# A change to a kernel

A Trainium2 kernel in Tile. Each change is traced through the code before it is run; then its result is given, and at the end why.

## The inputs

From the reference program:

~~~python
D_MODEL = 2048
BATCH = 1
SEQ = 512
DEPTH = 1
MIX_WIDTH = D_MODEL
ATTN_HEADS = 8
HEAD_DIM = 128
ATTN_WIDTH = ATTN_HEADS * HEAD_DIM
LRU_HEADS = 8
LRU_WIDTH = MIX_WIDTH - ATTN_WIDTH
LRU_BLOCK = LRU_WIDTH // LRU_HEADS
CONV_WIDTH = 4
LRU_C = 8.0
D_FF = 4 * D_MODEL
Q_BLOCK = 128
N_MOD = 6
IN_COLS = 3 * ATTN_WIDTH + 2 * LRU_WIDTH
EPS = 1e-6
kernel_name = "hymba_stickbreak_rglru_sqrelu_adaln"
_drawn_inputs = setup_inputs
def setup_inputs(seed: int = 0) -> dict:
    key = jax.random.key(seed)
    ks = jax.random.split(key, 24)
    f32 = jnp.float32
    nrm = lambda k, shape, s: jax.random.normal(k, shape, f32) * s
    u = jax.random.uniform(ks[11], (DEPTH, LRU_WIDTH), f32, 0.9, 0.999)
    a_base = u ** (1.0 / LRU_C)
    lru_lambda = jnp.log(a_base) - jnp.log1p(-a_base)
    return {
        "x": nrm(ks[0], (BATCH, SEQ, D_MODEL), 1.0),
        "c": nrm(ks[1], (BATCH, D_MODEL), 1.0),
        "w_ada": nrm(ks[2], (DEPTH, D_MODEL, N_MOD * D_MODEL), 0.5 * D_MODEL ** -0.5),
        "b_ada": nrm(ks[3], (DEPTH, N_MOD * D_MODEL), 0.02),
        "g_norm_mix": 1.0 + nrm(ks[4], (DEPTH, D_MODEL), 0.02),
        "w_in": nrm(ks[5], (DEPTH, D_MODEL, IN_COLS), D_MODEL ** -0.5),
        "w_conv": nrm(ks[6], (DEPTH, CONV_WIDTH, LRU_WIDTH), CONV_WIDTH ** -0.5),
        "b_conv": nrm(ks[7], (DEPTH, LRU_WIDTH), 0.02),
        "w_rg_a": nrm(ks[8], (DEPTH, LRU_HEADS, LRU_BLOCK, LRU_BLOCK), LRU_BLOCK ** -0.5),
        "b_rg_a": nrm(ks[9], (DEPTH, LRU_WIDTH), 0.02),
        "w_rg_x": nrm(ks[10], (DEPTH, LRU_HEADS, LRU_BLOCK, LRU_BLOCK), LRU_BLOCK ** -0.5),
        "b_rg_x": nrm(ks[12], (DEPTH, LRU_WIDTH), 0.02),
        "lru_lambda": lru_lambda,
        "g_attn_out": 1.0 + nrm(ks[13], (DEPTH, ATTN_WIDTH), 0.02),
        "g_lru_out": 1.0 + nrm(ks[14], (DEPTH, LRU_WIDTH), 0.02),
        "w_out": nrm(ks[15], (DEPTH, MIX_WIDTH, D_MODEL), MIX_WIDTH ** -0.5),
        "g_norm_mlp": 1.0 + nrm(ks[16], (DEPTH, D_MODEL), 0.02),
        "w_mlp_in": nrm(ks[17], (DEPTH, D_MODEL, D_FF), D_MODEL ** -0.5),
        "w_mlp_out": nrm(ks[18], (DEPTH, D_FF, D_MODEL), D_FF ** -0.5),
        "g_norm_final": 1.0 + nrm(ks[19], (D_MODEL,), 0.02),
    }
def setup_inputs(seed=0):
    import zlib
    import numpy as np
    out = dict(_drawn_inputs(seed))
    spreads = {}
    factors = {'g_norm_mix': 8.0,
     'b_conv': 4.353,
     'b_rg_a': 37.388,
     'b_rg_x': 30.725,
     'g_attn_out': 105.027,
     'g_lru_out': 111.875,
     'g_norm_mlp': 17.925,
     'g_norm_final': 24.5}
    for name, (base, spread) in spreads.items():
        noise = np.random.default_rng([zlib.crc32(name.encode()), seed]).standard_normal(out[name].shape)
        drawn = base * np.exp(spread * noise) if base else spread * noise
        out[name] = __import__('jax').numpy.asarray(drawn.astype(out[name].dtype))
    for name, factor in factors.items():
        out[name] = (out[name] * factor).astype(out[name].dtype)
    return out
~~~

## The kernel

This version passes the check below. Parts that the changes do not touch are left out, as marked.

~~~python
import itertools
import math
from contextlib import ExitStack
import concourse.bass as bass
import concourse.tile as tile
from concourse import bass_isa
from concourse import mybir
from concourse._compat import with_exitstack
F32 = mybir.dt.float32
F32R = mybir.dt.float32r
AF = mybir.ActivationFunctionType
ALU = mybir.AluOpType
PSUM = bass.MemoryType.PSUM
P = 128
S = 512
D = 2048
NK = D // P
HEADS = 8
AW = 1024
DFF = 8192
EPS = 1e-6
QSCALE = 128.0 ** -0.5
C_BADA = 0
C_GMIX = 96
C_GMLP = 112
C_GFIN = 128
C_GATT = 144
C_GLRU = 152
C_CONV = 160
C_BCONV = 192
C_BRA = 200
C_BRX = 208
C_LAM = 216
NPK = 224
SH1, SC1, GT1, SH2, SC2, GT2 = range(6)
URGENT = 150
EVAC = 88
PAD, SHIFT = 8, 16
BUFS = {"cb": 2, "a": 64, "ga": 2, "n": 5}
COLS = {
# ... lines 41 to 43 left out
STAGES = {
# ... lines 45 to 49 left out
BANKS = ["mm"] * 4 + ["z"] * 3 + ["o"]
BANKS2 = ["o"] + ["z"] * 3 + ["mm"] * 4
PBUFS = {"mm": 4, "z": 3, "o": 1}
# ... lines 53 to 66 left out
):
    nc = tc.nc
    sp = ctx.enter_context(tc.tile_pool(name="sp", bufs=1))
    region = {}
    pools, split_tag = {}, itertools.cycle(["w4"] * 4 + ["w5"])
    def stage(name):
        side, tags = STAGES[name]
        for tag in [t for t, (_, _, s) in pools.items() if s == side]:
            del pools[tag]
        region[side].close()
        pool = region[side].enter_context(tc.tile_pool(name=name, bufs=1, reuse_waits="tile", side=side))
        for tag, bufs in tags.items():
            pools[tag] = pool, bufs, side
            new(tag)
    pp = ctx.enter_context(tc.tile_pool(name="pp", bufs=1, space=PSUM))
    dp = ctx.enter_context(tc.tile_pool(name="dp", bufs=1, space=bass.MemoryType.DRAM))
    count = [0]
    def T(tag, dt=F32, cols=None):
        return new(next(split_tag) if tag == "w4" else tag, dt, cols)
    def new(tag, dt=F32, cols=None):
        count[0] += 1
        pool, bufs = (sp, BUFS[tag]) if tag in BUFS else pools[tag][:2]
        return pool.tile([P, cols or COLS[tag]], dt, tag=tag, name=f"{tag}_{count[0]}", bufs=bufs)
    def bank(tag):
        count[0] += 1
        return pp.tile([P, S], F32, tag=tag, name=f"ps_{tag}_{count[0]}", bufs=PBUFS[tag])
    def const(cols, name, dt=F32):
        return sp.tile([P, cols], dt, tag=name, name=name)
    act = nc.scalar.activation
    stt = nc.vector.scalar_tensor_tensor
    tt = nc.vector.tensor_tensor
    mm = nc.tensor.matmul
    def f32(ap):
        return ap.bitcast(F32)
    def low(out, full, high):
        tt(out=out, in0=full, in1=f32(high), op=ALU.subtract)
    def split(full, tag):
        h = T(tag, F32R)
        act(h, full, AF.Copy)
        lo = T(tag, F32R)
        low(lo, full, h)
        return h, lo
    vec = const(NPK, "vec")
    ones, ntri, nones_r = const(P, "ones"), const(P, "ntri", F32R), const(P, "nones_r", F32R)
    top = ctx.enter_context(tc.tile_pool(name="top", bufs=1, side="right"))
    cmask, eps, gm2 = const(P, "cmask"), const(1, "eps"), const(NK, "gm2")
    nspl, spe, shb = const(HEADS, "nspl"), const(HEADS, "spe"), const(2 * HEADS, "shb")
    mods, gm1, spl = (top.tile([P, n], F32, tag=t, name=t) for n, t in ((96, "mods"), (NK, "gm1"), (HEADS, "spl")))
# ... lines 115 to 123 left out
    def col(base, j):
        return vec[:, base + j : base + j + 1]
# ... lines 126 to 149 left out
    def later(ins):
        return tc.keep_in_program_order(ins)
    def mod(m, j):
        return mods[:, m * NK + j : m * NK + j + 1]
    class Rows:
        def __init__(self, *ms):
            self.todo = [(m * NK + j, q) for m in ms for j in range(NK) for q in range(2)]
            self.tiles = {}
        def load(self, n, tags):
            queue = nc.sync if tags is MID else nc.sync if tags is LATE else nc.sync
            for _ in range(n):
                if self.todo and tags:
                    i, q = self.todo.pop(0)
                    t = T(next(tags))[:, :1024]
                    later(queue.dma_start(t, w_adaT[i * P : (i + 1) * P, q * 1024 : (q + 1) * 1024]))
                    self.tiles[i, q] = t
# ... lines 166 to 186 left out
    MID = itertools.cycle(["x"])
    LATE = itertools.cycle(["x", "tt"])
    tags2 = [MID]
    def weights(src, tag=None, urgent=URGENT, pin=False):
        n = src.shape[-1] if len(src.shape) == 2 else src.shape[1] * src.shape[2]
        with tc.high_priority(offset=urgent):
# ... lines 193 to 205 left out
    class Half:
        def __init__(self, ap, tok):
            self.ap, self.tok = ap, tok
        def __getitem__(self, at):
            assert at[1] == self.tok
            return self.ap
    def mm3(out, wh, wl, ah, al, start, stop, pin=False, **kw):
        first = mm(out, wh, ah, start=start, stop=False, **kw)
        if pin:
            later(first)
        mm(out, wh, al, start=False, stop=False, **kw)
        mm(out, wl, ah, start=False, stop=stop, **kw)
    def blk(o):
        return slice(o * P, (o + 1) * P)
    class Lane:
        def __init__(self):
            self.queue, self.wait = [], 0.0
        def add(self, *gens):
            self.queue += gens
        def next(self):
            if not self.queue:
                return False
            try:
                self.wait += next(self.queue[0]) or 0.0
            except StopIteration:
                self.queue.pop(0)
            return True
        def run(self, dt):
            self.wait -= dt
            while self.wait <= 1e-6 and self.next():
                pass
            if not self.queue:
                self.wait = max(self.wait, 0.0)
        def drain(self):
            while self.next():
                pass
            self.wait = 0.0
    bg, bgl, bg2 = Lane(), Lane(), Lane()
    def tick(dt=1.0):
        for lane in (bg, bgl, bg2):
            lane.run(dt)
    def ending(load, step, ks, done, dt=0.5):
        w = [load(k) for k in ks]
        for o in range(4):
            for k, w_ in zip(ks, w):
                step(k, w_, [o])
            done(o)
            tick(dt)
    def group(banks, ks, src, operand, done, begun=(0, None)):
        def step(k, w, os=range(4)):
            for o in os:
                mm3(banks[o], w[0][:, blk(o)], w[1][:, blk(o)], *operand(k), k == ks[0], k == ks[-1])
        for i, k in enumerate(ks[:-2]):
            if i == begun[0] and begun[1]:
                begun[1]()
            step(k, weights(src(k)))
            tick()
        ending(lambda k: weights(src(k)), step, ks[-2:], done)
    def rnorm(*args):
        return list(rnorm_steps(*args))[1]
    def rnorm_steps(accs, n, ptag, tok=slice(0, S), r=None):
        m = T("n")[:, tok]
        if ptag is None:
# ... lines 269 to 284 left out
        tt(out=m, in0=m, in1=r, op=ALU.mult)
        stt(out=m, in0=m, scalar=-0.5, in1=r, op0=ALU.mult, op1=ALU.mult)
        stt(out=r, in0=m, scalar=1.5, in1=r, op0=ALU.add, op1=ALU.mult)
        yield r_
    def add_square(acc, src, tmp, first):
        if first:
            act(acc, src, AF.Square)
        else:
            act(tmp, src, AF.Square)
            tt(out=acc, in0=acc, in1=tmp, op=ALU.add)
    XR, XG = 3 * AW, 4 * AW
    acc = T("n")
    xs, xhl, hT = {}, {}, {}
    def load_x(k):
        xs[k] = T("a")
        with tc.high_priority(offset=XPRI):
            ins = nc.sync.dma_start(xs[k], xT[blk(k), :])
            if k == 0:
                later(ins)
        add_square(acc, xs[k], T("n"), k == 0)
    def prep1(k, tags):
        rows.row(SC1, k, tags)
        g = gm1[:, k : k + 1]
        stt(out=g, in0=mod(SC1, k), scalar=1.0, in1=col(C_GMIX, k), op0=ALU.add, op1=ALU.mult)
        h, lo = T("a", F32R), T("a", F32R)
        act(h, xs[k], AF.Copy, scale=g)
        stt(out=lo, in0=xs[k], scalar=g, in1=f32(h), op0=ALU.mult, op1=ALU.subtract)
        xhl[k] = h, lo
    def prep2(k):
        rows.row(SH1, k, EARLY)
        t = xs[k]
        stt(out=t, in0=t, scalar=gm1[:, k : k + 1], in1=r1, op0=ALU.mult, op1=ALU.mult)
        h, lo = T("a", F32R), T("a", F32R)
        act(h, t, AF.Identity, bias=mod(SH1, k))
        stt(out=lo, in0=t, scalar=mod(SH1, k), in1=f32(h), op0=ALU.add, op1=ALU.subtract)
        hT[k] = (h, lo)
    def copy(i, out, src):
        if i % 2:
            act(out, src, AF.Copy)
        else:
            nc.vector.tensor_copy(out, src)
    AHEAD, XPRI = 3, 42
    def weights1(k, halves=(0, 1)):
        return [weights(w_in[blk(k), XR + i * 512 : XR + (i + 1) * 512], tag="a", urgent=min(k * 28, URGENT), pin=True) for i in halves]
    RPRI = 250
    EARLY = itertools.cycle(["x", "tt"] * 3 + ["x"])
# ... lines 331 to 370 left out
    def src_v(k, h0, n):
        return w_in[blk(k), 2 * AW + h0 * P : 2 * AW + (h0 + n) * P]
    def qk_evac(bs, h0, os=range(4)):
        for b in os:
            h, lo = T("a", F32R), T("a", F32R)
            s = QSCALE if b < 2 else 1.0
            with tc.high_priority(offset=EVAC):
                act(h, bs[b], AF.Copy, scale=s)
                stt(out=lo, in0=bs[b], scalar=s, in1=f32(h), op0=ALU.mult, op1=ALU.subtract)
            qk[(b // 2, h0 + b % 2)] = (h, lo)
    def v_mm(bs, w, k, os=range(4)):
        (ah, al), (wh, wl) = hT[k], w
        for b in os:
            mm(bs[b], ah[:, blk(b)], wh, start=k == 0, stop=False)
            mm(bs[b], al[:, blk(b)], wh, start=False, stop=False)
            mm(bs[b], ah[:, blk(b)], wl, start=False, stop=k == NK - 1)
    v_tiles = {}
    def v_evac(bs, h0, os=range(4)):
# ... lines 389 to 411 left out
    def qk_group(h0, begun=(0, None)):
        bs = [bank("mm") for _ in range(4)]
        group(bs, range(NK), lambda k: src_qk[blk(k), :, h0 * P : (h0 + 2) * P], lambda k: hT[k], lambda o: qk_evac(bs, h0, [o]), begun)
    def v_group(h0):
        bs = [bank("mm") for _ in range(4)]
        load, step = lambda k: weights(src_v(k, h0, 4)), lambda k, w, os: v_mm(bs, w, k, os)
        for k in range(NK - 2):
            step(k, load(k), range(4))
            tick()
        ending(load, step, range(NK - 2, NK), lambda o: v_evac(bs, h0, [o]))
# ... lines 422 to 431 left out
        tt(out=spl, in0=spl, in1=e, op=ALU.add)
# ... lines 433 to 453 left out
        tt(out=t, in0=t, in1=r1, op=ALU.mult)
# ... lines 455 to 478 left out
        tt(out=y, in0=pi, in1=y, op=ALU.mult)
        yield 0.5
    def scans(os):
# ... lines 482 to 486 left out
        for i, o in enumerate(os):
# ... lines 488 to 491 left out
            yield 0.5
        for i, o in enumerate(os):
            act(m[i], m[i], AF.Sqrt)
        for i, o in enumerate(os):
            y = conv_y[o]
            tt(out=y, in0=m[i], in1=y, op=ALU.mult)
# ... lines 498 to 500 left out
    def lru_out(o0):
        for o in range(o0, o0 + 4):
            act(xg_t[o], xg_t[o], AF.Gelu_apprx_tanh)
        yield 1.0
        for o in range(o0, o0 + 4):
            g = xg_t[o]
            tt(out=g, in0=conv_y[o], in1=g, op=ALU.mult)
            add_square(acc_l, g, T("n"), o == 0)
            yield 1.0
    acc_a = T("n")
    AT = {0: (0, 0), 1: (1, 0), 3: (1, 384), 2: (2, 0)}
    TB = [(0, 512), (512, 512), (1024, 256)]
    def cols(j, t0):
        b, off = AT[j]
        return slice(off + t0 - P * j, off + S - P * j)
    def tcols(j, t0):
        b, off = AT[j]
        return slice(TB[b][0] + off + t0 - P * j, TB[b][0] + off + S - P * j)
    def scores(hd):
        (qh, ql), (kh, kl) = qk[(0, hd)], qk[(1, hd)]
        zb = [bank("z") for _ in range(3)]
        for j in (0, 1, 3, 2):
            out = zb[AT[j][0]][:, cols(j, P * j)]
            mm3(
                out, kh[:, blk(j)], kl[:, blk(j)], qh[:, P * j :], ql[:, P * j :], j != 3, False, pin=j == 0,
                skip_group_check=True,
            )
        e = T("tt")
        for b, v in ((0, slice(0, P)), (1, slice(0, P)), (1, slice(384, S)), (2, slice(0, P))):
            tt(out=zb[b][:, v], in0=zb[b][:, v], in1=cmask, op=ALU.add)
        for b, (o, n) in enumerate(TB):
            act(e[:, o : o + n], zb[b][:, :n], AF.Abs)
        act(e, e, AF.Exp, scale=-1.0)
        act(e, e, AF.Ln, bias=1.0)
        for b, (o, n) in enumerate(TB):
            stt(out=e[:, o : o + n], in0=zb[b][:, :n], scalar=0.0, in1=e[:, o : o + n], op0=ALU.max, op1=ALU.add)
        nh, nl = T("tt", F32R), T("tt", F32R)
        with tc.high_priority(offset=EVAC):
            act(nh, e, AF.Copy)
            low(nl, e, nh)
        return zb, nh, nl
    def shares(zb, nh, nl):
        pin = True
        for part in (nh, nl):
            for j, i in ((j, i) for j in (0, 1, 3, 2) for i in range(j, 4)):
                st = ntri if i == j else nones_r
                ins = mm(
                    zb[AT[j][0]][:, cols(j, P * i)], st, part[:, tcols(i, P * i)], start=False,
                    stop=i == 3 and part is nl, skip_group_check=True,
                )
                if pin:
                    later(ins)
                pin = False
        w = T("tt")
        for b, (o, n) in enumerate(TB):
            act(w[:, o : o + n], zb[b][:, :n], AF.Exp)
        wh, wl = T("tt", F32R), T("tt", F32R)
        act(wh, w, AF.Copy)
        low(wl, w, wh)
        return w, wh, wl
    def values(hd, w, wh, wl):
        ob = bank("o")
        for j in range(4):
            vh, vl = vt[(hd, j)]
            c = tcols(j, P * j)
            mm3(ob[:, P * j :], vh, vl, wh[:, c], wl[:, c], j == 0, j == 3, pin=j == 0)
        o = T("a")
        act(o, ob, AF.Copy)
        add_square(acc_a, o, w[:, :S], hd == 0)
        o_t.append(o)
# ... lines 571 to 585 left out
    def adas(m):
        for j in range(NK):
            if tags2[0] is MID:
                rows2.row(m, j, MID)
                yield pace[0]
            else:
                for q in range(2):
                    rows2.row(m, j, LATE, q)
                    yield pace[0] / 2
        ready.add(m)
    pace = [3.2]
    def ensure(m):
        while m not in ready:
            assert bg2.next()
    mixed = {}
    def mix(k, src, gcol, r):
        stt(out=src, in0=src, scalar=gcol, in1=r, op0=ALU.mult, op1=ALU.mult)
        mixed[k] = split(src, "a")
    def attn_mix():
        r_a = rnorm([acc_a], AW, None)
        yield 2.0
        for o in range(HEADS):
            mix(o, o_t[o], col(C_GATT, o), r_a)
            yield 1.6
    def lru_mix():
        r_l = rnorm([acc_l], AW, None)
        yield 0.93
        for o in range(HEADS):
            mix(HEADS + o, xg_t[o], col(C_GLRU, o), r_l)
            yield 0.42
    def xg_group(o0, tags):
        bs = [bank(t) for t in tags]
        def evac(b):
            t = T("a")
            copy(b, t, bs[b])
            xg_t[o0 + b] = t
        group(bs, range(NK), lambda k: w_in[blk(k), XG + o0 * P : XG + (o0 + 4) * P], lambda k: hT[k], evac)
    bgl.add(lru_shift(), *[conv(o) for o in range(4)])
    bg.add(pair(0))
    qk_group(2)
    bg.drain()
    bg.add(pair(2))
    bg2.add(adas(GT1), adas(SC2), adas(SH2))
    v_group(4)
    bg.drain()
    pace[0] = 1.6
    def recurrence():
        pace[0] = 3.2
        bgl.add(*[gates(o) for o in range(4)], scans(range(4)), *[conv(o) for o in range(4, 8)])
    qk_group(4, (8, recurrence))
    bg.add(pair(4))
    qk_group(6, (8, lambda: bgl.add(*[gates(o) for o in range(4, 8)], scans(range(4, 8)))))
    bg.drain()
    bg.add(pair(6))
    xg_group(0, BANKS[:4])
    bg.drain()
    bgl.drain()
    bg.add(attn_mix())
    bgl.add(lru_out(0))
    tags2[0] = LATE
    rows2.load(5, LATE)
    xg_group(4, BANKS[4:])
    bg.drain()
    bgl.add(lru_out(4))
    bgl.add(lru_mix())
    x1 = {}
    acc1 = T("n")
    ALL = slice(0, S)
    def product(bs, src, operand, ks, tok, first=None, last=None, held=None, keep=None, each=None, part=None, urgent=URGENT):
        first = ks[0] if first is None else first
        last = ks[-1] if last is None else last
        w = {}
        def chunk(bs, k, os=range(4)):
            (wh, wl), (ah, al) = w[k], operand(k)
            for o in os:
                mm3(
                    bs[o][:, tok], wh[:, blk(o)], wl[:, blk(o)], ah[:, tok], al[:, tok], k == first, k == last,
                    skip_group_check=True,
                )
        for k in ks:
            if held is not None and k in held:
                wh, wl = held[k]
            else:
                wh, wl = weights(src(k), keep and keep.get(k), urgent)
                if keep and k in keep:
                    held[k] = (wh, wl)
            w[k] = wh, wl
            if each is None:
                chunk(bs, k)
                tick()
        if each is not None:
            for o in range(len(bs)):
                for i, k in enumerate(ks):
                    part(o, i)
                    chunk(bs, k, [o])
                    tick(0.25)
                each(o)
    def out_src(g):
        return lambda k: w_out[blk(k), g * 512 : (g + 1) * 512]
    def out_evac(outs, g, tok, held=None):
        for o in range(4):
            k = g * 4 + o
            if k not in x1:
                x1[k] = T("a")
            if held:
                xr_ = held[o // 2][:, o % 2 * S : (o % 2 + 1) * S]
            else:
                xr_ = T("n")
                nc.sync.dma_start(xr_[:, tok], xT[blk(k), tok])
            t = x1[k][:, tok]
            stt(out=t, in0=outs[o], scalar=mod(GT1, k), in1=xr_[:, tok], op0=ALU.mult, op1=ALU.add)
            add_square(acc1[:, tok], t, xr_[:, tok], k == 0)
    A_, L_ = list(range(HEADS)), list(range(HEADS, NK))
    mx = lambda k: mixed[k]
    b0, b1 = [bank(t) for t in BANKS[:4]], [bank(t) for t in BANKS[4:]]
    pace[0] = 2.2
    product(b0, out_src(0), mx, A_, ALL, 0, NK - 1)
    product(b1, out_src(1), mx, A_, ALL, 0, NK - 1)
    bgl.drain()
    pace[0] = 2.2
    product(b0, out_src(0), mx, L_, ALL, 0, NK - 1)
    ensure(GT1)
    out_evac(b0, 0, ALL)
    product(b1, out_src(1), mx, L_, ALL, 0, NK - 1)
    out_evac(b1, 1, ALL)
    b0 = [bank(t) for t in BANKS[:4]]
    product(b0, out_src(2), mx, A_, ALL, last=NK - 1)
    ensure(SC2)
    ensure(SH2)
    stage("sums")
    product(b0, out_src(2), mx, L_, ALL, first=0)
    out_evac(b0, 2, ALL)
    stage("mlp")
    stt(
        out=gm2, in0=mods[:, SC2 * NK : (SC2 + 1) * NK], scalar=1.0, in1=vec[:, C_GMLP : C_GMLP + NK],
        op0=ALU.add, op1=ALU.mult,
    )
    KP = NK // 2
    NG = DFF // 512
    HT = 256
    A, B = slice(0, HT), slice(HT, S)
    q_ = lambda i: slice(i * HT, (i + 1) * HT)
    raw_h, raw_l, fin, fin2, half2, other, sums_ = {}, {}, {}, {}, {}, {}, {}
    partD = [dp.tile([P, 6 * S], F32, name=f"part_{g}") for g in range(NG)]
    sumD = [dp.tile([P, 4 * S], F32, name=f"sum_{g}") for g in range(NG)]
    LAST = NG - 4, NG - 3
    p21D = [dp.tile([P, 2 * S], F32, name=f"p21_{g}") if g in LAST else None for g in range(NG)]
    x1D = [dp.tile([P, S], F32, name=f"x1_{k}") for k in range(NK)]
    x2D = [dp.tile([P, S], F32, name=f"x2_{k}") for k in range(4)]
    def prep_a(r2):
        for k in PAIRED:
            j, c = k % KP, k // KP
            if c == 0:
                fin[j], raw_h[j], raw_l[j] = T("a"), T("a", F32R), T("a", F32R)
            t = T("n")[:, :HT]
            stt(out=t, in0=x1[k][:, A], scalar=gm2[:, k : k + 1], in1=r2[:, A], op0=ALU.mult, op1=ALU.mult)
            h = raw_h[j][:, q_(c)]
            act(h, t, AF.Identity, bias=mod(SH2, k))
            act(fin[j][:, q_(c)], t, AF.Identity, bias=mod(SH2, k))
            stt(out=raw_l[j][:, q_(c)], in0=t, scalar=mod(SH2, k), in1=f32(h), op0=ALU.add, op1=ALU.subtract)
            yield 0.7
    def prep_b(r2):
        for k in BACK:
            j, c = k % KP, k // KP
            if c == 0:
                fin2[j] = T("a")
            t = T("n")[:, :HT]
            stt(out=t, in0=x1[k][:, B], scalar=gm2[:, k : k + 1], in1=r2[:, B], op0=ALU.mult, op1=ALU.mult)
            hl = T("a", F32R)
            act(hl[:, q_(0)], t, AF.Identity, bias=mod(SH2, k))
            act(fin2[j][:, q_(c)], t, AF.Identity, bias=mod(SH2, k))
            stt(out=hl[:, q_(1)], in0=t, scalar=mod(SH2, k), in1=f32(hl[:, q_(0)]), op0=ALU.add, op1=ALU.subtract)
            (half2 if c else other)[j] = hl
            yield 0.8
    def sums():
        for j in range(KP)[::-1]:
            f1, f2 = fin[j], fin2[j]
            s12, s34 = T("n"), T("n")
            tt(out=s12[:, q_(0)], in0=f2[:, q_(0)], in1=f2[:, q_(1)], op=ALU.subtract)
            tt(out=s34[:, q_(0)], in0=f1[:, q_(0)], in1=f2[:, q_(0)], op=ALU.subtract)
            tt(out=s12[:, q_(1)], in0=s12[:, q_(0)], in1=f1[:, q_(0)], op=ALU.subtract)
            tt(out=s34[:, q_(1)], in0=f1[:, q_(1)], in1=s12[:, q_(1)], op=ALU.add)
            sums_[j] = [split(t, "a") for t in (s12, s34)]
            yield 3.0 if j > 4 else 1.0
    def norm3(tok, prep, ptag):
        yield 5.0
        rnorm([acc1], D, ptag, tok, r2)
        yield 0.5
        yield from prep(r2)
    def in_src(f0):
        return lambda k: w_mlp_in[blk(k), f0 : f0 + 512]
    def keep_parts(g, r11, r12, r22, r21, dt=1.0):
        for n, r in enumerate((r11, r12, r22, r21)):
            if g:
                act(r, r, AF.Relu)
            act(r, r, AF.Square)
            if n < 3 or p21D[g]:
                for i, t in enumerate(split(r, "a")):
                    dst = (
                        partD[g].rearrange("p (b f i t) -> p b f i t", b=2, f=3, i=2)[:, :, n, i, :] if n < 3
                        else p21D[g].rearrange("p (b i t) -> p b i t", b=2, i=2)[:, :, i, :]
                    )
                    nc.gpsimd.dma_start(dst, f32(t).rearrange("p (b t) -> p b t", b=2))
            yield dt
        dst = sumD[g].rearrange("p (b n t) -> p b n t", b=2, n=4)
        s1, s2 = T("a"), T("a")
        for n, (out, i0, i1, op) in enumerate((
            (s1, r21, r22, ALU.subtract), (s2, s1, r11, ALU.subtract), (r11, r11, r21, ALU.subtract),
            (r12, r12, s2, ALU.add),
        )):
            tt(out=out, in0=i0, in1=i1, op=op)
            nc.gpsimd.dma_start(dst[:, :, n, :], out.rearrange("p (b t) -> p b t", b=2))
            yield dt
    def hold_parts(g, r11, r12, r22, r21):
        out = {}
        for n, r in (("11", r11), ("12", r12), ("22", r22), ("21", r21)):
            act(r, r, AF.Relu)
            act(r, r, AF.Square)
# ... lines 804 to 807 left out
        for n, o, i0, i1, op in (
            ("s1", s1, r21, r22, ALU.subtract), ("s2", s2, s1, r11, ALU.subtract), ("s3", r11, r11, r21, ALU.subtract),
            ("s4", r12, r12, s2, ALU.add),
        ):
            tt(out=o, in0=i0, in1=i1, op=op)
# ... lines 813 to 815 left out
            elif n == "s4":
                for n, o in (("s2", s2), ("s3", r11), ("s4", r12)):
                    out[n] = split(o, "a")
                    yield 0.8
        for b in range(2):
            pairs[2 * g + b] = {n: tuple(t[:, q_(b)] for t in ts) for n, ts in out.items()}
    def relu_half(bs):
        rs = T("a"), T("a")
        for r, b in zip(rs, bs):
            act(r, b, AF.Relu)
        return rs
    PAIRED = [k for j in range(KP) for k in (j, j + KP)]
    BACK = [k for j in range(KP)[::-1] for k in (j, j + KP)]
    def halves(bs):
        return [b[:, q_(i)] for b in bs for i in range(2)]
    def half_product(bs, src, operand, ks, held, keep={}):
        for k in ks:
            wh, wl = held[k] if k in held else weights(src(k), keep.get(k, "w4"))
            if k in keep:
                held[k] = wh, wl
            ah, al = operand(k)
            for o, out in enumerate(halves(bs)):
                mm3(
                    out, wh[:, blk(o)], wl[:, blk(o)], ah, al, k == ks[0] and o % 2 == 0, k == ks[-1],
                    skip_group_check=True,
                )
            tick()
    def mixed_half(tok):
        return lambda k: [t[:, tok] for t in mixed[k]]
    def h2_half(tok):
        def of(k):
            j, c = k % KP, k // KP
            if tok.start == 0:
                return raw_h[j][:, q_(c)], raw_l[j][:, q_(c)]
            side = half2 if c else other
            while j not in side:
                assert bg.next()
            return side[j][:, q_(0)], side[j][:, q_(1)]
        return of
    r2 = T("n")
    order = A_ + L_
    x3 = [T("ts") for _ in range(2)]
    for i, t in enumerate(x3):
        nc.sync.dma_start(
            t.rearrange("p (b t) -> p b t", b=2),
            xT[(12 + 2 * i) * P : (14 + 2 * i) * P, :].rearrange("(b p) t -> p b t", p=P),
        )
    b2 = [bank("z") for _ in range(2)]
    held = {}
    half_product(b2, out_src(3), mixed_half(A), order, held, dict(zip(order[8:], ["w3"] * 3 + ["w4"] * 5)))
    out_evac(halves(b2), 3, A, x3)
    b2 = [bank("mm") for _ in range(2)]
    for k in range(12):
        nc.gpsimd.dma_start(x1D[k], x1[k])
    bg.add(norm3(A, prep_a, "o"))
    half_product(b2, out_src(3), mixed_half(B), order[::-1], held)
    bg.drain()
    with tc.high_priority(offset=URGENT):
        out_evac(halves(b2), 3, B, x3)
    for k in range(12, NK):
        nc.gpsimd.dma_start(x1D[k], x1[k])
    b2 = [bank("z"), bank("mm")]
    bg.add(norm3(B, prep_b, "z"), sums())
    held = {}
    half_product(b2, in_src(0), h2_half(A), PAIRED, held, dict(zip(PAIRED[6:], ["w3"] * 3 + ["ts"] * 2 + ["w4"] * 5)))
    r11, r12 = relu_half(b2)
    b2 = [bank("o"), bank("mm")]
    half_product(b2, in_src(0), h2_half(B), BACK, held)
    r21, r22 = relu_half(b2)
    bg.add(keep_parts(0, r11, r12, r22, r21, 0.7))
    SETW, SETE = 200, 330
    def operands(src):
        with tc.high_priority(offset=SETW):
            r = T("raw")
            nc.sync.dma_start(r.rearrange("p (c f) -> p c f", c=2), src)
            t = T("ts")
            tt(
                out=t[:, : 2 * HT].rearrange("p (a b) -> p a b", a=2),
                in0=r[:, HT : 3 * HT].rearrange("p (a b) -> p a b", a=2),
                in1=r[:, q_(0)].unsqueeze(1).broadcast_to([P, 2, HT]), op=ALU.add,
            )
            h, lo = T("w3", F32R), T("w3", F32R)
            act(h, r[:, HT:], AF.Copy)
            tt(out=t[:, q_(2)], in0=t[:, q_(0)], in1=r[:, q_(2)], op=ALU.add)
            tt(out=t[:, q_(3)], in0=t[:, q_(2)], in1=r[:, q_(3)], op=ALU.add)
            low(lo, r[:, HT:], h)
            out = {n: (h[:, q_(i)], lo[:, q_(i)]) for i, n in enumerate(("11", "22", "21"))}
            h, lo = T("w4", F32R), T("w4", F32R)
            act(h, t, AF.Copy)
            low(lo, t, h)
            for i, n in enumerate(("t1", "t3", "t2", "t4")):
                out[n] = h[:, q_(i)], lo[:, q_(i)]
        return out
    PRODUCTS = [("11", "11"), ("s2", "t2"), ("12", "21"), ("s3", "t3"), ("s1", "t1"), ("s4", "22"), ("22", "t4")]
    turn = itertools.cycle(["z"] * 3 + ["mm"] * 4 + ["o"])
    loaded = [None]
    def strassen(src, acts, after=None, pre=None, before=None, js=range(8), at=0):
        bs = [bank(next(turn)) for _ in PRODUCTS]
        if pre:
            n, ts = pre
            with tc.high_priority(offset=SETE):
                for b, t in zip(bs, ts):
                    act(b, t, AF.Copy)
                for b, t in zip(bs[5:], load_pre(n, (5, 6), nc.scalar)):
                    act(b, t, AF.Copy)
        for n_, j in enumerate(js):
            if before and n_ == at:
                loaded[0] = before()
            w, a = operands(src(j)), acts(j)
            for b, (an, wn) in zip(bs, PRODUCTS):
                (ah, al), (wh, wl) = a[an], w[wn]
                for i in range(2):
                    out, st = b[:, q_(i)], j == js[0] and i == 0 and not pre
                    kw = dict(skip_group_check=True)
                    mm(out, wh[:, blk(i)], ah, start=st, stop=False, **kw)
                    mm(out, wh[:, blk(i)], al, start=False, stop=False, **kw)
                    mm(out, wl[:, blk(i)], ah, start=False, stop=j == js[-1], **kw)
            if after:
                after(j)
            tick()
        return bs
    def combine(bs, c, u, u2, u3):
        p1, p6, p2, p7, p5, p3, p4 = bs
        act(c, p1, AF.Copy)
        tt(out=u2, in0=p6, in1=c, op=ALU.add)
        tt(out=c, in0=p2, in1=c, op=ALU.add)
        tt(out=u3, in0=p7, in1=u2, op=ALU.add)
        tt(out=u, in0=p5, in1=u3, op=ALU.subtract)
        tt(out=u2, in0=p5, in1=u2, op=ALU.subtract)
        tt(out=u2, in0=p3, in1=u2, op=ALU.add)
        tt(out=u3, in0=p4, in1=u3, op=ALU.add)
        return c, u2, u, u3
    def acts_in(j):
        while j not in sums_:
            assert bg.next()
        rh, rl, (s12, s34) = raw_h[j], raw_l[j], sums_[j]
        return {
            "11": (rh[:, q_(0)], rl[:, q_(0)]), "12": (rh[:, q_(1)], rl[:, q_(1)]),
            "22": (half2[j][:, q_(0)], half2[j][:, q_(1)]),
            "s1": (s12[0][:, q_(0)], s12[1][:, q_(0)]), "s2": (s12[0][:, q_(1)], s12[1][:, q_(1)]),
            "s3": (s34[0][:, q_(0)], s34[1][:, q_(0)]), "s4": (s34[0][:, q_(1)], s34[1][:, q_(1)]),
        }
    pairs, loaded_s = {}, {}
    def load_pair(p):
        g, b = p // 2, p % 2
        ts = [T("a", F32R) for _ in range(3)]
        for f, t in enumerate(ts):
            nc.sync.dma_start(f32(t), partD[g][:, (b * 3 + f) * S : (b * 3 + f + 1) * S])
        ss = [T("a", F32R) for _ in range(2)]
        for i, t in enumerate(ss):
            nc.sync.dma_start(f32(t), sumD[g][:, (b * 2 + i) * S : (b * 2 + i + 1) * S])
        loaded_s[p] = ss
        pairs[p] = {n: (t[:, q_(0)], t[:, q_(1)]) for n, t in zip(("11", "12", "22"), ts)}
    def split_pair(p):
        for i, t in enumerate(loaded_s.pop(p)):
            h = T("a", F32R)
            act(h, f32(t), AF.Copy)
            low(t, f32(t), h)
            for n in range(2):
                pairs[p][f"s{2 * i + n + 1}"] = h[:, q_(n)], t[:, q_(n)]
    def acts_out(q):
        p = ORDER[q]
        while p not in pairs:
            assert bg.next()
        return pairs[p]
    NO, NP = 4, DFF // 256
    parts = [
        (0, range(8)), (1, range(8)), (2, range(8)), (3, range(16)), (2, range(8, 16)), (1, range(8, 16)), (0, range(8, 24)),
        (1, range(16, 24)), (2, range(16, 24)), (3, range(16, 28)), (0, range(24, NP)), (1, range(24, NP)), (2, range(24, NP)),
    ]
    final = range(28, NP)
    ORDER = [28, 29, 0, 1, 2, 3, 30, 31] + list(range(4, 28))
    sets = [p for _, ps in parts for p in ps]
    todo = {}
    for q, p in enumerate(ORDER):
        if p < NP - 4:
            use = sets.index(q)
            todo.setdefault(use - 7 - q % 8 + q % 8 * 3 // 2, []).append((load_pair, p))
            todo.setdefault(use - 2, []).append((split_pair, p))
    at = itertools.count(-8)
    def after_set():
        for f, p in todo.get(next(at), []):
            f(p)
    LEAD, ROWS = 3, (2.7, 1.3)
    def ada_late(m):
        def load(i):
            t = T("n")
            tc.keep_in_program_order(nc.sync.dma_start(t, w_adaT[(m * NK + i // 4) * P : (m * NK + i // 4 + 1) * P, i % 4 * S : (i % 4 + 1) * S]))
            return t
        ts = [load(i) for i in range(LEAD)]
        for i in range(4 * NK):
            t, q = ts.pop(0), i % 4
            if i + LEAD < 4 * NK:
                ts.append(load(i + LEAD))
            yield pace[0]
            if q == 0:
                ga = T("ga")
            ins = stt(
                out=t, in0=t, scalar=1.0, in1=cb[q // 2][:, q % 2 * S : (q % 2 + 1) * S], op0=ALU.mult, op1=ALU.mult,
                accum_out=ga[:, q : q + 1],
            )
            tc.keep_in_program_order(ins)
            if q == 3:
                tt(out=ga[:, :2], in0=ga[:, :2], in1=ga[:, 2:4], op=ALU.add)
                stt(
                    out=mod(m, i // 4), in0=ga[:, 0:1], scalar=ga[:, 1:2], in1=col(C_BADA, m * NK + i // 4),
                    op0=ALU.add, op1=ALU.add,
                )
        ready.add(m)
    pace[0] = ROWS[0]
    w_pair = w_mlp_in.rearrange("(c k p) f -> k p c f", c=2, p=P)
    for g in range(1, NG):
        if g == 2:
            bg2.add(ada_late(GT2))
        last = (lambda j: after_set()) if g == NG - 1 else None
        bs = strassen(lambda j: w_pair[j][:, :, g * 512 : (g + 1) * 512], acts_in, last, js=range(KP)[:: -1 if g == 1 else 1])
        with tc.high_priority(offset=SETE):
            r = [T("a") for _ in range(4)]
            q11, q12, q22, q21 = combine(bs, *r)
            rs = q12, q11, q21, q22
        bg.add((keep_parts if g < NG - 2 else hold_parts)(g, *rs))
    pace[0] = ROWS[1]
    bg2.wait += 5.0
    prodD = [[dp.tile([P, S], F32, name=f"prod_{n}_{i}") for i in range(7)] for n in range(NO)]
    w_blocks = w_mlp_out.rearrange("(g c b p) d -> g b p c d", c=2, b=2, p=P)
    x2 = {}
    acc2 = None
    def load_pre(n, js, queue=nc.gpsimd):
        ts = [T("n") for _ in js]
        for t, j in zip(ts, js):
            queue.dma_start(t, prodD[n][j])
        return ts
    def quarters(n, q11, q12, q22, q21):
        for i in range(2):
            for q, o, tok in ((q11, 2, A), (q12, 0, A), (q22, 0, B), (q21, 2, B)):
                yield n * 4 + o + i, tok, q[:, q_(i)]
    yD = [dp.tile([P, S], F32, name=f"y_{i}") for i in range(4)]
    p21 = {}
    nxt = None
    def load_x2(ks, src):
        for k in ks:
            x2[k] = T("a")
            nc.gpsimd.dma_start(x2[k], src[k])
    for i, (n, ps) in enumerate(parts):
        seen = {m for m, _ in parts[: i + 1]}
        left = [m for m, _ in parts[i + 1 :]]
        def before():
            if left and left[0] in seen:
                ensure(GT2)
                return left[0], load_pre(left[0], range(5))
        def after(p, n=n, early=(ps[4],) if n not in left and n < NO - 1 else ()):
            after_set()
            if p in early:
                load_x2(range(n * 4, n * 4 + 4), x1D)
            if i == len(parts) - 1 and p == ps[5]:
                load_x2(range(12, NK), x1D)
        src = lambda q: w_blocks[ORDER[q] // 2][ORDER[q] % 2][:, :, n * 512 : (n + 1) * 512]
        bs = strassen(src, acts_out, after, nxt, before, ps, 12 if i == 3 else 0)
        nxt = loaded[0]
        if n not in left:
            cs = [T("cb"), T("cb")]
            qs = [t[:, j * S : (j + 1) * S] for t in cs for j in range(2)]
            with tc.high_priority(offset=SETE):
                qs = combine(bs, *qs)
            if n == NO - 1:
                for q, d in zip(qs, yD):
                    nc.gpsimd.dma_start(d, q)
                continue
            if acc2 is None:
                acc2 = T("a")
            with tc.high_priority(offset=SETW):
                for k, tok, q in quarters(n, *qs):
                    t = x2[k][:, tok]
                    stt(out=t, in0=q, scalar=mod(GT2, k), in1=t, op0=ALU.mult, op1=ALU.add)
                for k, q in zip(range(n * 4, n * 4 + 4), qs):
                    add_square(acc2, x2[k], q, k == 0)
                    if n == 0:
                        nc.gpsimd.dma_start(x2D[k], x2[k])
        else:
            with tc.high_priority(offset=SETE):
                for j, b in enumerate(bs):
                    t = T("a")
                    copy(j + 1, t, b)
                    nc.gpsimd.dma_start(prodD[n][j], t)
    rf = T("n")
    NF = DFF // P
    final = ORDER[final[0] :]
    last = [p // 2 * 4 + c * 2 + p % 2 for p in final for c in range(2)]
    b4 = [bank(next(turn)) for _ in range(4)]
    ys = [T("n") for _ in range(4)]
    for t, d in zip(ys, yD):
        nc.sync.dma_start(t, d)
    for k, tok, q in quarters(NO - 1, *ys):
        act(b4[k % 4][:, tok], q, AF.Copy)
    for p in final:
        t = T("a", F32R)
        nc.sync.dma_start(f32(t), p21D[p // 2][:, p % 2 * S : (p % 2 + 1) * S])
        p21[p] = t[:, q_(0)], t[:, q_(1)]
    load_x2(range(4), x2D)
    def hid_half(tok):
        def of(f):
            p, c = f // 4 * 2 + f % 2, f // 2 % 2
            h, lo = pairs[p][("11", "12")[c]] if tok.start == 0 else pairs[p]["22"] if c else p21[p]
            return Half(h, tok), Half(lo, tok)
        return of
    def outp_src(g):
        return lambda k: w_mlp_out[blk(k), g * 512 : (g + 1) * 512]
    def mlp_evac(bs, k0, tok, os=None):
        for o in range(len(bs)) if os is None else os:
            k = k0 + o
            t = x2[k][:, tok]
            stt(out=t, in0=bs[o][:, tok], scalar=mod(GT2, k), in1=t, op0=ALU.mult, op1=ALU.add)
    rp = {}
    def square(tok, k):
        q = T("ts" if k < 14 else "cb")
        act(q[:, tok], x2[k][:, tok], AF.Square)
        sq[k] = q
    def sums(tok, k):
        if k == 11:
            rp[tok.start] = bank("z")
        mm(rp[tok.start][:, tok], ones, sq[k][:, tok], start=k == 11, stop=k == NK - 1)
    sq = {11: acc2}
    def norm4(tok):
        rnorm(None, D, rp[tok.start], tok, rf)
        yield 1.0
        for k in range(NK):
            t = x2[k][:, tok]
            stt(out=t, in0=t, scalar=col(C_GFIN, k), in1=rf[:, tok], op0=ALU.mult, op1=ALU.mult)
            (nc.scalar if k % 2 else nc.sync).dma_start(outT[blk(k), tok], t)
            yield 0.7
    held = {}
    tags = ["w4"] * 3 + ["w3"] * 2 + ["w4"] * 2 + ["w3"]
    product(b4, outp_src(3), hid_half(A), last, A, -1, -1, held=held, keep=dict(zip(last, tags)))
    mlp_evac(b4, 12, A)
    for k in range(12, NK):
        square(A, k)
    def part(o, i):
        if o == 0 and i == 3:
            for k in range(11, NK):
                sums(A, k)
            bg.add(norm4(A))
        if o > 0 and i == 3:
            sums(B, 10 + o)
    def each(o):
        mlp_evac(b4, 12, B, [o])
        square(B, 12 + o)
    product(b4, outp_src(3), hid_half(B), last, B, -1, last[-1], held=held, each=each, part=part)
    bg.drain()
    sums(B, 14)
    sums(B, 15)
    bg.add(norm4(B))
    bg.drain()
TABLES = [
    ("natural_log_exp_and_others", {AF.Ln, AF.Exp}),
# ... lines 1170 to 1175 left out
def place_tables(nc):
    block = max(nc.main_func.blocks, key=lambda b: len(b.instructions))
    special = set().union(*(fs for _, fs in TABLES))
    todo = list(block.instructions)
    uses = [(n, i.func) for n, i in enumerate(todo) if i.opcode == "Activation" and i.func in special]
    at, done, before = 0, {}, -1
    while at < len(uses):
        run = lambda fs: next((m for m in range(at, len(uses)) if uses[m][1] not in fs), len(uses))
        name, fs = max(TABLES, key=lambda t: run(t[1]))
        done.setdefault(before, []).append(name)
        at = run(fs)
        before = uses[at - 1][0]
    first = next(n for n, i in enumerate(todo) if i.opcode == "Activation")
    out = []
    for n, i in enumerate(todo):
        if n == first:
            out += [("load", x) for x in done.get(-1, [])]
        out.append(i)
# ... lines 1194 to 1200 left out
    for b in nc.main_func.blocks:
        if b is not block and any(i.name in names for i in b.instructions):
            b.instructions = [i for i in b.instructions if i.name not in names]
    block.instructions = made
def _layout(inputs):
    import numpy as np
    f = lambda n: np.asarray(inputs[n])
    cols = lambda a: a.reshape(-1, P).T
    pk = np.concatenate(
        [
# ... lines 1211 to 1221 left out
def kernel(**inputs):
# ... lines 1223 to 1226 left out
    from concourse.bass_utils import run_bass_kernel_spmd as _run
    nc = _bacc.Bacc("TRN2", target_bir_lowering=False, num_devices=1)
    arrays, args = {}, []
    for name, a in _layout(inputs).items():
        a = _np.ascontiguousarray(a)
        arrays[f"in_{name}_dram"] = a
        args.append(nc.dram_tensor(f"in_{name}_dram", a.shape, _mybir.dt.from_np(a.dtype), kind="ExternalInput").ap())
    args.append(nc.dram_tensor("out_0_dram", (D, S), F32, kind="ExternalOutput").ap())
    with _tile.TileContext(nc) as tc:
        hybrid_layer_kernel(tc, *args)
    place_tables(nc)
# ... lines 1238 to 1240 left out
~~~

## The check

Each version is built for the chip and then run in the instruction-level simulator with its race detector on. The run must end, and the outputs must be finite and agree with the reference within bounds. A version can fail by a data race, a semaphore race, a deadlock, NaN or inf, wrong values, a read of memory that it has not written, or a refusal by the build. The simulator fills memory that was never written with NaN and refuses most reads of bytes that still belong to an earlier tile. Tile gives a tile its slot at its first write; tiles of one tag take their slots in the order in which the code first writes them, while other ready work may be reordered; a deadlock over slots is found when the kernel is built.

## Change 1, to the kernel above

~~~diff
--- before.py
+++ after.py
@@ -722,6 +722,7 @@
     )
     KP = NK // 2
     NG = DFF // 512
+    PLAIN = range(KP)[::-1][:2]
     HT = 256
     A, B = slice(0, HT), slice(HT, S)
     q_ = lambda i: slice(i * HT, (i + 1) * HT)
@@ -757,8 +758,8 @@
             stt(out=hl[:, q_(1)], in0=t, scalar=mod(SH2, k), in1=f32(hl[:, q_(0)]), op0=ALU.add, op1=ALU.subtract)
             (half2 if c else other)[j] = hl
             yield 0.8
-    def sums():
-        for j in range(KP)[::-1]:
+    def sums(js):
+        for j in js:
             f1, f2 = fin[j], fin2[j]
             s12, s34 = T("n"), T("n")
             tt(out=s12[:, q_(0)], in0=f2[:, q_(0)], in1=f2[:, q_(1)], op=ALU.subtract)
@@ -766,7 +767,7 @@
             tt(out=s12[:, q_(1)], in0=s12[:, q_(0)], in1=f1[:, q_(0)], op=ALU.subtract)
             tt(out=s34[:, q_(1)], in0=f1[:, q_(1)], in1=s12[:, q_(1)], op=ALU.add)
             sums_[j] = [split(t, "a") for t in (s12, s34)]
-            yield 3.0 if j > 4 else 1.0
+            yield 3.0
     def norm3(tok, prep, ptag):
         yield 5.0
         rnorm([acc1], D, ptag, tok, r2)
@@ -875,14 +876,14 @@
     for k in range(12, NK):
         nc.gpsimd.dma_start(x1D[k], x1[k])
     b2 = [bank("z"), bank("mm")]
-    bg.add(norm3(B, prep_b, "z"), sums())
+    bg.add(norm3(B, prep_b, "z"), sums(range(KP)[::-1][len(PLAIN):]))
     held = {}
     half_product(b2, in_src(0), h2_half(A), PAIRED, held, dict(zip(PAIRED[6:], ["w3"] * 3 + ["ts"] * 2 + ["w4"] * 5)))
     r11, r12 = relu_half(b2)
     b2 = [bank("o"), bank("mm")]
     half_product(b2, in_src(0), h2_half(B), BACK, held)
     r21, r22 = relu_half(b2)
-    bg.add(keep_parts(0, r11, r12, r22, r21, 0.7))
+    bg.add(keep_parts(0, r11, r12, r22, r21, 0.7), sums(PLAIN[::-1]))
     SETW, SETE = 200, 330
     def operands(src):
         with tc.high_priority(offset=SETW):
@@ -907,9 +908,28 @@
                 out[n] = h[:, q_(i)], lo[:, q_(i)]
         return out
     PRODUCTS = [("11", "11"), ("s2", "t2"), ("12", "21"), ("s3", "t3"), ("s1", "t1"), ("s4", "22"), ("22", "t4")]
+    QUADS = [(2, "11", 1, "12", 3), (5, "11", 0, "12", 2), (7, "21", 0, "22", 2), (6, "21", 1, "22", 3)]
     turn = itertools.cycle(["z"] * 3 + ["mm"] * 4 + ["o"])
+    def plain(src, a, bs, first):
+        with tc.high_priority(offset=SETW):
+            r = T("raw")
+            nc.sync.dma_start(r.rearrange("p (c f) -> p c f", c=2), src)
+            h, lo = T("w4", F32R), T("w4", F32R)
+            act(h, r, AF.Copy)
+            low(lo, r, h)
+        for n, *terms in QUADS:
+            for an, q in zip(terms[::2], terms[1::2]):
+                ah, al = a[an]
+                for i in range(2):
+                    out, w = bs[n][:, q_(i)], slice(q * HT + i * P, q * HT + (i + 1) * P)
+                    st = first and i == 0 and an in ("11", "21")
+                    kw = dict(stop=False, skip_group_check=True)
+                    mm(out, h[:, w], ah, start=st, **kw)
+                    mm(out, h[:, w], al, start=False, **kw)
+                    mm(out, lo[:, w], ah, start=False, **kw)
+        tick()
     loaded = [None]
-    def strassen(src, acts, after=None, pre=None, before=None, js=range(8), at=0):
+    def strassen(src, acts, after=None, pre=None, before=None, js=range(8), at=0, side=None):
         bs = [bank(next(turn)) for _ in PRODUCTS]
         if pre:
             n, ts = pre
@@ -918,6 +938,13 @@
                     act(b, t, AF.Copy)
                 for b, t in zip(bs[5:], load_pre(n, (5, 6), nc.scalar)):
                     act(b, t, AF.Copy)
+        if side is not None:
+            x = bank("o")
+            for j in PLAIN:
+                plain(src(j), acts_plain(j), bs + [x], j == js[0])
+            with tc.high_priority(offset=SETE):
+                act(side, x, AF.Copy)
+            js = js[len(PLAIN):]
         for n_, j in enumerate(js):
             if before and n_ == at:
                 loaded[0] = before()
@@ -925,7 +952,7 @@
             for b, (an, wn) in zip(bs, PRODUCTS):
                 (ah, al), (wh, wl) = a[an], w[wn]
                 for i in range(2):
-                    out, st = b[:, q_(i)], j == js[0] and i == 0 and not pre
+                    out, st = b[:, q_(i)], j == js[0] and i == 0 and not pre and (side is None or bs.index(b) in (0, 1, 3, 4))
                     kw = dict(skip_group_check=True)
                     mm(out, wh[:, blk(i)], ah, start=st, stop=False, **kw)
                     mm(out, wh[:, blk(i)], al, start=False, stop=False, **kw)
@@ -934,13 +961,17 @@
                 after(j)
             tick()
         return bs
-    def combine(bs, c, u, u2, u3):
+    def combine(bs, c, u, u2, u3, side=False):
         p1, p6, p2, p7, p5, p3, p4 = bs
         act(c, p1, AF.Copy)
         tt(out=u2, in0=p6, in1=c, op=ALU.add)
         tt(out=c, in0=p2, in1=c, op=ALU.add)
         tt(out=u3, in0=p7, in1=u2, op=ALU.add)
-        tt(out=u, in0=p5, in1=u3, op=ALU.subtract)
+        if side:
+            tt(out=u, in0=u, in1=u3, op=ALU.subtract)
+            tt(out=u, in0=p5, in1=u, op=ALU.add)
+        else:
+            tt(out=u, in0=p5, in1=u3, op=ALU.subtract)
         tt(out=u2, in0=p5, in1=u2, op=ALU.subtract)
         tt(out=u2, in0=p3, in1=u2, op=ALU.add)
         tt(out=u3, in0=p4, in1=u3, op=ALU.add)
@@ -955,6 +986,11 @@
             "s1": (s12[0][:, q_(0)], s12[1][:, q_(0)]), "s2": (s12[0][:, q_(1)], s12[1][:, q_(1)]),
             "s3": (s34[0][:, q_(0)], s34[1][:, q_(0)]), "s4": (s34[0][:, q_(1)], s34[1][:, q_(1)]),
         }
+    def acts_plain(j):
+        rh, rl = raw_h[j], raw_l[j]
+        out = {n: (rh[:, q_(i)], rl[:, q_(i)]) for i, n in enumerate(("11", "12"))}
+        out.update({n: (t[j][:, q_(0)], t[j][:, q_(1)]) for n, t in (("21", other), ("22", half2))})
+        return out
     pairs, loaded_s = {}, {}
     def load_pair(p):
         g, b = p // 2, p % 2
@@ -1028,10 +1064,11 @@
         if g == 2:
             bg2.add(ada_late(GT2))
         last = (lambda j: after_set()) if g == NG - 1 else None
-        bs = strassen(lambda j: w_pair[j][:, :, g * 512 : (g + 1) * 512], acts_in, last, js=range(KP)[:: -1 if g == 1 else 1])
+        side = T("a") if g == 1 else None
+        bs = strassen(lambda j: w_pair[j][:, :, g * 512 : (g + 1) * 512], acts_in, last, js=range(KP)[:: -1 if g == 1 else 1], side=side)
         with tc.high_priority(offset=SETE):
-            r = [T("a") for _ in range(4)]
-            q11, q12, q22, q21 = combine(bs, *r)
+            r = [side if side is not None and i == 1 else T("a") for i in range(4)]
+            q11, q12, q22, q21 = combine(bs, *r, side=side is not None)
             rs = q12, q11, q21, q22
         bg.add((keep_parts if g < NG - 2 else hold_parts)(g, *rs))
     pace[0] = ROWS[1]
~~~

### Trace

1. Hunks in order:
 - `PLAIN = range(KP)[::-1][:2]`, that is 7, 6.
 - `sums(js)` takes its list. Its yield becomes 3.0 for every j. It touches tags "n" and "a".
 - The first `bg.add` sums only 5..0. After `keep_parts(0, ...)`, `sums(PLAIN[::-1])` (6, 7) is queued.
 - `QUADS` and `plain` are new: tags "raw" and "w4", with matmuls into banks 2, 5, 6 and 7 of the list.
 - `strassen` gains `side`, an extra `bank("o")`, a changed `js` and a changed `st`.
 - `combine` gains a branch for `u`.
 - `acts_plain` reads `raw_h`, `raw_l`, `other`, `half2`.
 - The g loop passes `side = T("a")` for g == 1 and reuses it as `r[1]`.

2. Algebra. Let q0..q3 be the quarters of `r`. From `operands`, "11" = q1, "22" = q2, "21" = q3, t1 = q0+q1, t3 = q0+q2, t2 = q0+q1+q2, t4 = the sum of all four. `combine` gives c = p1+p2 = A11q1+A12q3. u2 = p3+p5-p6-p1 = A11q0+A12q2. u = p5-p7-p6-p1 = A21q0+A22q2. u3 = p4+p7+p6+p1 = A21q1+A22q3. Index 2 is p2, which enters only c; index 5 is p3, which enters only u2; index 6 is p4, which enters only u3. The `QUADS` rows for 2, 5 and 6 match these. Index 7 is the u quadrant, added by `u - u3` and then `p5 + u`. Values are right.

3. Accumulation bits. For g = 1, `js[0]` is 7, so `first` is true at j = 7. The first term of each quad ("11" or "21") with i = 0 starts the bank. The i = 1 half then finds clear bits and overwrites, as the Trainium skill's PSUM page states for a matmul without the first flag. At j = 6 nothing starts. Afterwards `js` is 5..0, and at j = 5 the condition `bs.index(b) in (0, 1, 3, 4)` starts only the four untouched banks, so banks 2, 5 and 6 keep their sums.

4. Bank x never gets `stop=True`. Does its read fail? The same PSUM page says the last flag has no observable effect, and every matmul here carries `skip_group_check=True`. x is "o" with one slot. Its predecessor is read out by `relu_half`, and it is itself read by `act(side, x, AF.Copy)` before g = 2 takes "o" from `turn`. Closed.

5. Operands. `plain` copies a 1024-column `r` into "w4", a size `operands` already uses for `t`. Calls to `T("w4")` in g = 1: 2·2 + 6·2 = 16, as before (8·2), so the w4/w5 phase is unchanged. `tt(out=u, in0=p5, in1=u)` has one PSUM input. `other[7]`, `other[6]` and `half2` are written by `prep_b`. All legal and written.

6. Tag "a" has 64 slots (`BUFS`), and lifetimes moved. Held through all g: `raw_h` and `raw_l` 16, `half2` 8, `sums_` 8·4 = 32, together 56. That leaves 8. One group's results take 4 until the difference stage of `keep_parts`; each `split` takes 2 more. Can two groups' results now overlap? That depends on the lane.

7. Lane timing. `bg.drain()` leaves wait 0. An item runs at the first tick t not below the sum W of earlier yields. `norm3`: 0, 5, then `prep_b` items at 5.5 + 0.8m, ending at 18.3. Ticks 1 to 16 are the A half product, 17 to 32 the B half. Each `half2`/`other` entry is made before its use (m = 14 at tick 17, m = 15 at tick 18), so nothing is forced.

8. Sums 5, 4, 3, 2, 1, 0 have W = 18.3, 21.3, 24.3, 27.3, 30.3, 33.3 and end at 36.3. `keep_parts(0)` has eight yields of 0.7: 36.3 to 41.9. Sums 6 and 7 have W = 41.9 and 44.9 and end at 47.9. g = 1 owns ticks 33 to 40 (two from `plain`, six from the loop) and g = 2 owns 41 to 48. `acts_in` forces nothing: `sums_[0]` is made at tick 34, `sums_[6]` at 42, `sums_[7]` at 45, each before use.

9. Live "a" at the end of g = 1: raw 16, half2 8, fin/fin2 of 7 and 6 four, sums 24, giving 52. Group 0's four results plus up to two difference tiles give 58; group 1's four (side included) give at most 62. Fits. In g = 2, after `keep_parts(0)` ends: 52 + 4 = 56. Sum 6 peaks at 60 and leaves 58, sum 7 peaks at 62 and leaves 60. Fits.

10. `keep_parts(1)` starts at W = 47.9, at tick 48, the last tick of g = 2. Its n = 0 item squares one result and splits it: 60 + 2 = 62, and the split tiles die after their DMAs. None of the four results dies, because `(s1, r21, r22, ...)`, `(s2, s1, r11, ...)`, `(r11, r11, r21, ...)` and `(r12, r12, s2, ...)` read all of them later.

11. Then `combine` for g = 2 writes four new tiles from `r = [... T("a") ...]`: 56 + 4 + 4 = 64, every slot taken. Tick 49, after j = 0 of g = 3, runs n = 1 of `keep_parts(1)` (W = 48.9), whose `split(r, "a")` first-writes a 65th tile. Which of the 64 could be freed first? The 56 are read by every group to g = 15. Group 1's results need the difference stage, which follows this split and itself needs `s1, s2 = T("a"), T("a")`. Group 2's results need `keep_parts(2)`, queued behind `keep_parts(1)`. No last reader can run before the split gets its slot.

12. Can reordering help? First writes of a tag follow code order, and group 2's four come before this split even with `SETE`. Their order is fixed, so the cycle holds on every schedule.

13. The earlier version as a check of the model: sums at 18.3, 21.3, 24.3, 27.3, 28.3, 29.3, 30.3, 31.3, ending at 32.3; `keep_parts(0)` ended at 37.9 and the lane emptied. `keep_parts(1)`, added after tick 40, ran two items at tick 41 and one per tick to 47. It finished before g = 2's `combine`, so groups did not overlap this way and the count stayed near 62. The 3.0 yields plus the two deferred sums create the backlog.

14. Weighing: arithmetic, PSUM starts, operands and bank use close. The slot shortage on "a" is certain from the printed code: 64 slots held with a 65th required by the only path that frees any. The build's slot allocation should find a deadlock, before any value is computed.

Verdict before the run: it deadlocks (chance of passing: 7 in 100).

### Result

The version deadlocked.

~~~text
DeadlockException: Deadlock detected!
Tile a_1738_8653 (needed by I-8654, InstActivation from kernel.py::105) is waiting for a slot of tag 'a' of pool 'sp' (bufs=64); all of that tag's slots are held by a_1395_6587, a_1396_6588, a_1400_6612, a_1401_6613, a_1407_6654, a_1408_6655, a_1414_6684, a_1415_6685, a_1423_6731, a_1424_6732, a_1430_6761, a_1431_6762, a_1437_6791, a_1438_6792, a_1446_6838, a_1447_6839, a_1473_7006, a_1481_7037, a_1491_7085, a_1500_7132, a_1507_7162, a_1516_7209, a_1523_7239, a_1532_7282, a_1535_7304, a_1536_7306, a_1537_7308, a_1538_7310, a_1541_7354, a_1542_7356, a_1543_7358, a_1544_7360, a_1547_7404, a_1548 [cut]
Tile n_1777_8967 (needed by I-8968, InstDMACopy from kernel.py::1039) is waiting for a slot of tag 'n' of pool 'sp' (bufs=5); all of that tag's slots are held by n_1660_8135, n_1681_8269, n_1706_8454, n_1740_8660, n_1755_8787.
Tile ps_mm_1797_9104 (needed by I-9130, InstMatmult from kernel.py::957) is waiting for a slot of tag 'mm' of pool 'pp' (bufs=4); all of that tag's slots are held by ps_mm_1725_8588, ps_mm_1730_8593, ps_mm_1731_8594, ps_mm_1796_9103.
Tile ps_o_1798_9105 (needed by I-9136, InstMatmult from kernel.py::957) is waiting for a slot of tag 'o' of pool 'pp' (bufs=1); all of that tag's slots are held by ps_o_1726_8589.
Tile ps_z_1799_9106 (needed by I-9142, InstMatmult from kernel.py::957) is waiting for a slot of tag 'z' of pool 'pp' (bufs=3); all of that tag's slots are held by ps_z_1727_8590, ps_z_1728_8591, ps_z_1729_8592.
Tile w3_1829_9306 (needed by I-9308, InstActivation from kernel.py::899) is waiting for a slot of tag 'w3' of pool 'mlp' (bufs=6); all of that tag's slots are held by w3_1805_9114, w3_1806_9115, w3_1814_9181, w3_1815_9182, w3_1822_9245, w3_1823_9246.
Tile w4_1825_9252 (needed by I-9254, InstTensorTensor from kernel.py::102) is waiting for a slot of tag 'w4' of pool 'sums' (bufs=4); all of that tag's slots are held by w4_1807_9120, w4_1808_9121, w4_1816_9187, w4_1824_9251.
[cut]
~~~

## Trying a fix

Steps 10 to 12 found this fault. `a_1738_8653` is the 65th tile of tag 'a' (bufs=64), for a `Copy` issued from line 105, the one in `split`; the list of holders is cut. The waits on 'n', 'mm', 'o', 'z', 'w3' and 'w4' are likely its consequences. The uniform `yield 3.0` set it off.

~~~diff
--- before.py
+++ after.py
@@ -768,5 +768,5 @@
             tt(out=s34[:, q_(1)], in0=f1[:, q_(1)], in1=s12[:, q_(1)], op=ALU.add)
             sums_[j] = [split(t, "a") for t in (s12, s34)]
-            yield 3.0
+            yield 2.0 if j < 6 else 1.0
     def norm3(tok, prep, ptag):
         yield 5.0
~~~

Sums 5 to 0 run at ticks 19 to 29, peaking at 59 tiles of "a". `keep_parts(0)` starts at tick 33, sums 6 and 7 follow at 38 and 39, and the lane is empty at 40. `keep_parts(1)` then ends at tick 47, before the `combine` of g = 2, which reaches only 60. Both late sums also precede `ada_late`, sparing "n". The remaining risk is a hidden second fault in `plain` or the unstopped bank x; their algebra and starts recount correctly. Chance of passing: 85 in 100.

The patched version passed the check.

The run confirms that the new pacing removes the slot deadlock; it does not confirm the tick counts, and the patched version was not run on a chip. The patch cures the fault and gives up the uniform 3.0 spacing of the sums, while plain sets and deferral stay. "The uniform `yield 3.0` set it off" is half the cause: the deferral put sums 6 and 7 behind `keep_parts(0, ...)`.

## Why change 1 failed

Results in lane `bg` keep their "a" slots until their difference stage has been issued, and here, where `acts_in` forces nothing, the lane issues it only when the yields queued ahead have been paid in ticks. The 56 operand tiles that every group from 2 to 15 reads leave room for two groups' results but for no split beside them. So one group's squaring and splitting must end, and its difference stage must have written `s1` and `s2`, which take "a" slots too, before the next group's `combine`. Before the change all the sums ran ahead of `keep_parts(0, ...)`, and the lane was empty when group 1's results were queued.

On a chip. The build stops while the instructions are being ordered, so no program exists and nothing reaches a chip.

The trace in hindsight. The verdict before the run was right. Steps 8 to 12 decided it, and they hold: the lane times, the full tag, and the split that needs one slot more. Whether the waiting split is n = 1 rests on the lane sum; the message prints only the activation. The result settles the slot doubt of step 6. For steps 2 to 5, the algebra, start flags and bank x, the patched version keeps those lines, so its run supports them on the simulator.

To carry over. When work is added to or re-paced in a background lane whose steps free tiles, sum its yields against the ticks. Where one group's results can be written while an earlier group's are still held, count the slots of the tag. Check that the earlier group's remaining steps still find the slots that they write before they release any.
